# A change to a kernel

A Trainium2 kernel in raw Bass. Each change is traced through the code before it is run; then its result is given, and at the end why.

## The inputs

From the reference program:

~~~python
D_MODEL = 1024
BATCH = 1
SEQ = 256
DEPTH = 1
D_RNN = 1024
RNN_BLOCKS = 16
RNN_BLOCK = D_RNN // RNN_BLOCKS
CONV_W = 4
RGLRU_C = 8.0
N_HEADS = 8
HEAD_DIM = 64
V_DIM = 2 * HEAD_DIM
ATT_QK = N_HEADS * 2 * HEAD_DIM
ATT_V = N_HEADS * V_DIM
Q_BLOCK = 128
N_BRANCH = 2
D_IN = 2 * D_RNN + 2 * ATT_QK + ATT_V + N_BRANCH * D_MODEL
NUM_BUCKETS = 32
MAX_EXACT = NUM_BUCKETS // 2
MAX_DISTANCE = 128
N_EXPERTS = 32
TOP_K = 4
D_FF = D_MODEL
SWIGLU_LIMIT = 7.0
SWIGLU_ALPHA = 1.702
MOE_BLOCK = 128
EPS = 1e-6
NEG_INF = -1e30
kernel_name = 'hybrid_rglru_diffattn_moe_block'
_drawn_inputs = setup_inputs
def setup_inputs(seed: int = 0) -> dict:
    key = jax.random.key(seed)
    ks = jax.random.split(key, 32)
    L = DEPTH
    def nrm(k, shape, scale):
        return jax.random.normal(k, shape, jnp.float32) * scale
    a0 = jax.random.uniform(ks[9], (L, D_RNN), jnp.float32, 0.9, 0.999)
    return {
        'x': nrm(ks[0], (BATCH, SEQ, D_MODEL), 1.0),
        'norm_mix_g': 1.0 + nrm(ks[1], (L, D_MODEL), 0.05),
        'w_in': nrm(ks[2], (L, D_MODEL, D_IN), D_MODEL ** -0.5),
        'conv_w': nrm(ks[3], (L, CONV_W, D_RNN), CONV_W ** -0.5),
        'conv_b': nrm(ks[4], (L, D_RNN), 0.02),
        'w_rg_a': nrm(ks[5], (L, RNN_BLOCKS, RNN_BLOCK, RNN_BLOCK), RNN_BLOCK ** -0.5),
        'b_rg_a': nrm(ks[6], (L, RNN_BLOCKS, RNN_BLOCK), 0.02),
        'w_rg_x': nrm(ks[7], (L, RNN_BLOCKS, RNN_BLOCK, RNN_BLOCK), RNN_BLOCK ** -0.5),
        'b_rg_x': nrm(ks[8], (L, RNN_BLOCKS, RNN_BLOCK), 0.02),
        'lru_lambda': jnp.log(a0) - jnp.log1p(-a0),
        'diff_lambda_q1': nrm(ks[10], (L, HEAD_DIM), 0.1),
        'diff_lambda_k1': nrm(ks[11], (L, HEAD_DIM), 0.1),
        'diff_lambda_q2': nrm(ks[12], (L, HEAD_DIM), 0.1),
        'diff_lambda_k2': nrm(ks[13], (L, HEAD_DIM), 0.1),
        'subln_g': 1.0 + nrm(ks[14], (L, V_DIM), 0.05),
        'rel_bias_table': nrm(ks[15], (NUM_BUCKETS, N_HEADS), 0.3),
        'w_proj_rnn': nrm(ks[16], (L, D_RNN, D_MODEL), D_RNN ** -0.5),
        'w_proj_att': nrm(ks[17], (L, ATT_V, D_MODEL), ATT_V ** -0.5),
        'w_out': nrm(ks[18], (L, D_MODEL, D_MODEL), D_MODEL ** -0.5),
        'norm_ffn_g': 1.0 + nrm(ks[19], (L, D_MODEL), 0.05),
        'w_router': nrm(ks[20], (L, D_MODEL, N_EXPERTS), D_MODEL ** -0.5),
        'b_router': nrm(ks[21], (L, N_EXPERTS), 0.01),
        'w_gate_e': nrm(ks[22], (L, N_EXPERTS, D_MODEL, D_FF), D_MODEL ** -0.5),
        'b_gate_e': nrm(ks[23], (L, N_EXPERTS, D_FF), 0.02),
        'w_up_e': nrm(ks[24], (L, N_EXPERTS, D_MODEL, D_FF), D_MODEL ** -0.5),
        'b_up_e': nrm(ks[25], (L, N_EXPERTS, D_FF), 0.02),
        'w_down_e': nrm(ks[26], (L, N_EXPERTS, D_FF, D_MODEL), D_FF ** -0.5),
        'b_down_e': nrm(ks[27], (L, N_EXPERTS, D_MODEL), 0.02),
        'norm_final_g': 1.0 + nrm(ks[28], (D_MODEL,), 0.05),
    }
def setup_inputs(seed=0):
    import zlib
    import numpy as np
    out = dict(_drawn_inputs(seed))
    spreads = {}
    factors = {'b_rg_a': 20.541,
     'b_rg_x': 14.037,
     'diff_lambda_q1': 4.374,
     'b_gate_e': 6.717,
     'b_up_e': 8.0,
     'b_down_e': 6.354,
     'b_router': 2.73}
    for name, (base, spread) in spreads.items():
        noise = np.random.default_rng([zlib.crc32(name.encode()), seed]).standard_normal(out[name].shape)
        drawn = base * np.exp(spread * noise) if base else spread * noise
        out[name] = __import__('jax').numpy.asarray(drawn.astype(out[name].dtype))
    for name, factor in factors.items():
        out[name] = (out[name] * factor).astype(out[name].dtype)
    return out
~~~

## The kernel

This version passes the check below. Parts that the changes do not touch are left out, as marked.

~~~python
import math
from contextlib import ExitStack
import numpy as np
import concourse.bass as bass
from concourse import mybir
F32 = mybir.dt.float32
I32 = mybir.dt.int32
ALU = mybir.AluOpType
ACT = mybir.ActivationFunctionType
AX_X = mybir.AxisListType.X
P = 128
D = 1024
KC = D // P
T = 256
TT = T // P
H = 8
HD = 64
VD = 128
RB = 64
NBUCKET = 32
NE = 32
TOPK = 4
JB = 64
JOBS = 50
MORE = JOBS - NE
CH = 512
NQ = 2
KQ = KC // NQ
DIFFS = 384
EPS = 1e-6
NEG = -1e30
LIMIT = 7.0
SWIGLU_ALPHA = 1.702
RGLRU_C = 8.0
LAM_INIT = 0.8 - 0.6 * math.exp(-0.3 * 0)
GELU_A = 0.044715
GELU_B = math.sqrt(2.0 / math.pi)
V_CONVW, V_CONVB, V_BA, V_BX, V_LAM, V_SUB = 0, 32, 40, 48, 56, 64
NV = 65
MIX = ["xr", "v", "q", "k", "gr", "g0", "g1"]
COLUMN = {"xr": 0, "gr": D, "q": 2 * D, "k": 3 * D, "v": 4 * D, "g0": 5 * D, "g1": 6 * D}
STREAM = [(m, c) for m in MIX + ["prnn", "patt", "out"] for c in range(D // CH)]
UNITS = ([(m, c, b) for m, c in STREAM if m != "out" for b in range(2)]
         + [("out", c, t) for t in range(TT) for c in range(D // CH)])
def unit(name, n=0):
    return [i for i, (m, _, _) in enumerate(UNITS) if m == name][n]
def units_through(i):
    return max(u for u, (m, c, _) in enumerate(UNITS) if (m, c) == STREAM[i]) + 1
# ... lines 49 to 59 left out
        out[b, m] = 1.0
    return out
SIGNALS = """gain_loaded gain_turned gain_ready x_loaded_0 x_loaded_1 vectors_loaded
block_diagonals_cleared block_diagonals_loaded onehot_loaded
rel_loaded lambda_vectors_loaded bias_vector_stored bias_tile_loaded router_loaded ffn_norm_loaded
final_norm_loaded
bias_rows_loaded x_again_loaded out_stored
identity_ready constants_ready query_zeros_ready bias_rows_cleared gates_turned_cleared
down_biases_cleared job_tiles_cleared
x_squared x_ms x_std x_normed vectors_turned vectors_ready norm_turned norm_low_ready norm_high_ready
bias_vector_done bias_vector_ready lambda_sums_ready lambda_exps_ready softplus_in
softplus_exp softplus_ready conv_ready gates_done gates_out decay_ready multiplier_in
multiplier_ready scan_ready gelu_square gelu_in gelu_tanh rnn_ready
# ... lines 73 to 80 left out
JOB_SIGNALS = """selection gathered gather_out gather_turned input expert_onehot gate_done gate_clamped
sigmoid gate_ready up_done up_clamped activation weighted_selection scatter_turned scatter_ready
activation_turned activation_out down_done output_half_out output_out scattered_first scattered""".split()
def hybrid_block(nc, A, out):
    with ExitStack() as ctx:
        def sb(name, shape, dt=F32):
            return ctx.enter_context(nc.sbuf_tensor(name, shape, dt))
        def sem(name):
            return ctx.enter_context(nc.semaphore(name))
        WG = sb("w_gate_sb", [P, KC, D])
        WU = sb("w_up_sb", [P, KC, D])
        WD = sb("w_down_sb", [P, KC, D])
        wst = WD[:, :, :].rearrange("p a n -> p (a n)").rearrange("p (s k n) -> p s k n", s=2, k=KC)
        arena = sb("arena", [P, 12, 2048])
        def tile(n, a=KC, off=0, size=2048):
            return arena[:, n, off:off + size].rearrange("p (a b) -> p a b", a=a)
        hT = tile(0)
# ... lines 98 to 113 left out
        x2 = tile(10, TT)
        tb = tile(11)
        WG_ODD = arena[:, 0:4, :].rearrange("p a n -> p (a n)").rearrange("p (k n) -> p k n", k=KC)
        scat = arena[:, 4, 0:512].rearrange("p (h t n) -> p h t n", h=2, t=TT)
        sel = tile(4, TT, 512, TT * JB)
        selw = tile(4, TT, 640, TT * 2 * JB)
        ohb = arena[:, 4, 896:896 + JB]
        jcol = tile(4, TT, 1024, TT * JOBS)
        gcol = tile(4, TT, 1024 + TT * JOBS, TT * JOBS)
        ohj = arena[:, 4, 1280:1280 + JOBS]
        junk = arena[:, 4, 1408:1408 + CH]
        gfrow = arena[:, 5, 0:D]
        brow = arena[:, 6, :].rearrange("p (m n) -> p m n", m=2)
        h2 = tile(7, TT)
        hfT = tile(8)
        xg = arena[:, 8, 0:512]
        xgT = [tile(8, 4, 512, 512), tile(5, 4, D, 512)]
        gm, uc = arena[:, 8, 1024:1536], arena[:, 8, 1536:2048]
        g2row = arena[:, 9, 0:D]
        bdrow = arena[:, 9, D:2 * D]
# ... lines 134 to 136 left out
        def rt(off, *shape):
            ap = arena[:, 11, off:off + math.prod(shape)]
            return ap.rearrange("p (a b) -> p a b", a=shape[0]) if len(shape) == 2 else ap
        r_log, r_gt, r_eq, r_rank, r_exp = (rt(64 * n, TT, NE) for n in range(5))
        r_mask, r_gate = rt(320, TT, NE), rt(384, TT, NE)
        r_max, r_nmx, r_ngt, r_need = rt(448, TT, 8), rt(464, TT), rt(466, TT), rt(468, TT)
        r_sum, r_inv = rt(470, TT), rt(472, TT)
        r_logT = arena[0:NE, 11, 512:512 + T]
        gateT = arena[:, 11, 768:768 + T]
        inclT, slotT = arena[0:NE, 11, 1280:1280 + T], arena[0:NE, 11, 1536:1536 + T]
        novf, ends, starts = (arena[0:NE, 11, 1792 + n:1793 + n] for n in range(3))
        extra, pairs = arena[0:1, 11, 1796:1797], arena[0:1, 11, 1797:1798]
        block64, owork = arena[0:NE, 11, 1800:1800 + MORE], arena[0:NE, 11, 1820:1820 + MORE]
        under = arena[0:1, 11, 1840:1840 + MORE // 2]
        ident = sb("ident", [P, P])
        ones = sb("ones", [P, T])
        iota_slot = sb("iota_slot", [P, 2 * JB])
        iota_job = sb("iota_job", [NE, JOBS])
        tri = sb("tri", [NE, NE])
        ecol = sb("ecol", [NE, 1])
        gain = sb("gain", [KC, P])
        gainT = sb("gainT", [P, KC])
        pv = sb("pv", [NV, P])
        pvT = sb("pvT", [P, NV])
        sp = sb("sp", [P, 8, KC])
        wr = sb("wr", [P, KC, NE])
        brt = sb("brt", [NE, 1])
        rel = sb("rel", [NBUCKET + 1, H])
        lamv = sb("lamv", [P, 4, HD])
        lam = sb("lam", [P, 8])
        small = sb("small", [P, TT, 8])
        sc = sb("sc", [P, 2, 768])
        wm = sb("wm", [P, 384])
        wT = sb("wT", [P, 384])
        st = sb("st", [P, 2, 12])
        jobi = sb("jobi", [1, 64], I32)
        bank = [ctx.enter_context(nc.psum_tensor(f"bank{i}", [P, 512], F32)) for i in range(8)]
        def halves(ps):
            return ps[:, :].rearrange("p (a b) -> p a b", a=2)
        def quarters(ps):
            return ps[:, :].rearrange("p (a b) -> p a b", a=4)
        head_size = P * (DIFFS + 1)
        scratch = nc.dram_tensor("bias_scratch", (H, head_size), F32, kind="Internal").ap()
        s = {n: sem(n) for n in SIGNALS}
        job = {n: sem(f"job_{n}") for n in JOB_SIGNALS}
# ... lines 182 to 185 left out
        W_EXP = {"gate": (A["w_gate_e"], WG), "gate_odd": (A["w_gate_e"], WG_ODD), "up": (A["w_up_e"], WU), "down": (A["w_down_e"], WD)}
        def broadcast(a, shape):
            return bass.AP(a.tensor, a.offset, [[0, P], [1, shape]])
        block = ctx.enter_context(nc.Block())
        @block.sync
        def _(eng):
# ... lines 192 to 194 left out
            def chunk(i):
                m, c = STREAM[i]
                if m in COLUMN:
                    w, col = A["w_in"][0], COLUMN[m] + c * CH
                else:
                    w, col = A[{"prnn": "w_proj_rnn", "patt": "w_proj_att", "out": "w_out"}[m]][0], c * CH
                if i >= 2:
                    eng.wait_ge(s["unit_done"], units_through(i - 2))
                eng.dma_start(wst[:, i % 2], w[:, col:col + CH].rearrange("(k p) n -> p k n", p=P)
                              ).then_inc(chunk_loaded[i % 2], 16)
# ... lines 205 to 235 left out
            def expert_load(m, q, expert):
                w, place = W_EXP[m]
                rows = D // NQ
                src = w[0][expert, q * rows:(q + 1) * rows, :].rearrange("a (p k) n -> p (a k) n", p=P)
                eng.dma_start(place[:, q * KQ:(q + 1) * KQ, :], src).then_inc(loaded[m][q], 16)
            first_late = STREAM.index(("gr", 0))
            for i in range(3, len(STREAM)):
                chunk(i)
                if first_late <= i < first_late + NQ:
                    expert_load("gate", i - first_late, slice(0, 1))
                    expert_load("up", i - first_late, slice(0, 1))
                if i == STREAM.index(("patt", 1)):
                    eng.wait_ge(s["rnn_ready"], 1)
                    eng.wait_ge(s["att_ready"], 4)
                    for q in range(NQ):
                        expert_load("gate_odd", q, slice(1, 2))
                if i == STREAM.index(("prnn", 1)):
                    eng.wait_ge(s["head_done"], H)
                    for t in range(TT):
                        eng.dma_start(x2[:, t, :], A["x"][0, t * P:(t + 1) * P, :]).then_inc(s["x_again_loaded"], 16)
            eng.wait_ge(s["bias_rows_cleared"], 1)
            eng.dma_start(brow[0:NE, 0, :], A["b_gate_e"][0]).then_inc(s["bias_rows_loaded"], 16)
            eng.dma_start(brow[0:NE, 1, :], A["b_up_e"][0]).then_inc(s["bias_rows_loaded"], 16)
            eng.wait_ge(s["unit_done"], unit("patt", 3) + 1)
            eng.dma_start(g2row, broadcast(A["norm_ffn_g"], D)).then_inc(s["ffn_norm_loaded"], 16)
            eng.wait_ge(s["down_biases_cleared"], 1)
            eng.dma_start(bdrow[0:NE, :], A["b_down_e"][0]).then_inc(s["bias_rows_loaded"], 16)
            eng.wait_ge(s["unit_done"], len(UNITS))
            for q in range(NQ):
                expert_load("down", q, slice(0, 1))
            eng.dma_start(gfrow, broadcast(A["norm_final_g"], D)).then_inc(s["final_norm_loaded"], 16)
            eng.wait_ge(s["job_table_ready"], 1)
            def expert_of(n):
                e = eng.value_load(jobi[0:1, n:n + 1] if isinstance(n, int) else jobi[0:1, bass.ds(n, 1)], min_val=0, max_val=NE - 1)
                return bass.ds(e, 1)
            def matrix(place, m, expert, n, extra=0):
                for q in range(NQ):
                    if m == "down" and q == NQ - 1:
                        eng.wait_ge(job["down_done"], n + (extra + 1))
                    else:
                        signals = NQ - 1 if m == "down" else NQ
                        eng.wait_ge(used[m], n * signals + (extra * signals + q + 1))
                    expert_load(place, q, expert)
            last4 = eng.value_load(jobi[0:1, JOBS + 2:JOBS + 3], min_val=NE - 4, max_val=JOBS - 6)
# ... lines 280 to 295 left out
            for t in range(TT):
                for half, ready in enumerate((s["fin_low"], s["fin_high"])):
                    eng.wait_ge(ready, t + 1)
                    eng.dma_start(out[0, t * P:(t + 1) * P, half * CH:(half + 1) * CH],
                                  h2[:, t, half * CH:(half + 1) * CH]).then_inc(s["out_stored"], 16)
            eng.wait_ge(s["out_stored"], 16 * 2 * TT)
        @block.gpsimd
        def _(eng):
            eng.memset(ident[:, :], 0.0).then_inc(s["identity_ready"], 1)
            eng.wait_ge(s["identity_ready"], 1)
            eng.affine_select(out=ident[:, :], in_=ident[:, :], compare_op=ALU.not_equal, fill=1.0, base=0,
                              pattern=[[-1, P]], channel_multiplier=1).then_inc(s["identity_ready"], 1)
            eng.wait_ge(s["identity_ready"], 2)
            eng.memset(rel[NBUCKET:NBUCKET + 1, :], NEG).then_inc(s["constants_ready"], 1)
            eng.wait_ge(s["constants_ready"], 1)
            eng.memset(blkd[:, :, :], 0.0).then_inc(s["block_diagonals_cleared"], 1)
            eng.wait_ge(s["block_diagonals_cleared"], 1)
            eng.memset(ones[:, :], 1.0).then_inc(s["constants_ready"], 1)
            eng.wait_ge(s["constants_ready"], 2)
            eng.iota(iota_slot[:, :].rearrange("p (a b) -> p a b", a=2), [[0, 2], [1, JB]], base=1,
                     channel_multiplier=0, allow_small_or_imprecise_dtypes=True).then_inc(s["constants_ready"], 1)
            eng.wait_ge(s["constants_ready"], 3)
            eng.iota(iota_job[:, :], [[1, JOBS]], base=0, channel_multiplier=0,
                     allow_small_or_imprecise_dtypes=True).then_inc(s["constants_ready"], 1)
            eng.wait_ge(s["constants_ready"], 4)
            eng.iota(ecol[:, :], [[1, 1]], base=0, channel_multiplier=1,
                     allow_small_or_imprecise_dtypes=True).then_inc(s["constants_ready"], 1)
            eng.wait_ge(s["constants_ready"], 5)
            eng.memset(tri[:, :], 1.0).then_inc(s["constants_ready"], 1)
            eng.wait_ge(s["constants_ready"], 6)
            eng.affine_select(out=tri[:, :], in_=tri[:, :], compare_op=ALU.is_ge, fill=0.0, base=0,
                              pattern=[[1, NE]], channel_multiplier=-1).then_inc(s["constants_ready"], 1)
            eng.wait_ge(s["constants_ready"], 7)
            eng.wait_ge(s["gates_done"], KC)
            eng.memset(qz[0][HD:P, :, :], 0.0).then_inc(s["query_zeros_ready"], 1)
            eng.wait_ge(s["query_zeros_ready"], 1)
            eng.memset(qz[1][0:HD, :, :], 0.0).then_inc(s["query_zeros_ready"], 1)
            eng.wait_ge(s["scores_ready"], H)
            eng.memset(gateT, 0.0).then_inc(s["gates_turned_cleared"], 1)
            eng.wait_ge(s["gates_turned_cleared"], 1)
            eng.wait_ge(s["unit_done"], unit("prnn", 3) + 1)
            eng.memset(brow[:, :, :], 0.0).then_inc(s["bias_rows_cleared"], 1)
            eng.wait_ge(s["bias_rows_cleared"], 1)
            eng.wait_ge(s["unit_done"], unit("patt", 3) + 1)
            eng.memset(bdrow, 0.0).then_inc(s["down_biases_cleared"], 1)
            eng.wait_ge(s["down_biases_cleared"], 1)
            eng.wait_ge(s["merged"], 4)
            eng.memset(ohj, 0.0).then_inc(s["job_tiles_cleared"], 1)
        @block.scalar
        def _(eng):
            for t in range(TT):
                eng.wait_ge(s[f"x_loaded_{t}"], 16)
                eng.activation(tile(2 + t)[:, 0:4, :].rearrange("p a b -> p (a b)"), hn[:, t, :], ACT.Square,
                               scale=D ** -0.5, accum_out=small[:, t, 0:1]).then_inc(s["x_squared"], 1)
                eng.wait_ge(s["x_ms"], t + 1)
# ... lines 351 to 408 left out
            def exps(h):
                b = h % 2
                eng.wait_ge(s["scores_ready"], h + 1)
                for n, (o, w) in enumerate(((0, 256), (256, 256), (512, 128), (640, 128))):
                    eng.activation(sc[:, b, o:o + w], sc[:, b, o:o + w], ACT.Exp, bias=st[:, b, n:n + 1],
                                   accum_out=st[:, b, 4 + n:5 + n]).then_inc(s["exps_done"], 1)
            def weights_out(h):
                if h >= 1:
                    eng.wait_ge(s["head_done"], h)
                eng.wait_ge(s["weights_turned"], h + 1)
                eng.activation(wT[:, :], bank[5][:, 0:384], ACT.Copy).then_inc(s["weights_out"], 1)
            def head_out(h):
                eng.wait_ge(s["head_done"], h + 1)
                eng.activation(oT[:, h, :], bank[6][:, 0:T], ACT.Copy
                               ).then_inc(s["head_out"], 1)
# ... lines 424 to 440 left out
            eng.activation(orr[:, :, :], orr[:, :, :], ACT.Sqrt).then_inc(s["heads_std"], 1)
            def squares(ready, squared, first):
                for n in range(first, first + 2):
                    t, c = divmod(n, 2)
                    eng.wait_ge(ready, n + 1)
                    if n > 0:
                        eng.wait_ge(squared, n)
                    eng.activation(junk, x2[:, t, c * CH:(c + 1) * CH], ACT.Square, scale=D ** -0.5,
                                   accum_out=small[:, t, c:c + 1]).then_inc(squared, 1)
            def norm(t, name, done):
                eng.wait_ge(s[f"{name}_ms"], t + 1)
                eng.activation(small[:, t, 3:4], small[:, t, 2:3], ACT.Sqrt).then_inc(s[f"{name}_std"], 1)
                eng.wait_ge(s[f"{name}_gained"], t + 1)
                eng.wait_ge(s[f"{name}_inverse"], t + 1)
                eng.activation(h2[:, t, CH:D], h2[:, t, CH:D], ACT.Copy, scale=small[:, t, 4:5]).then_inc(done, 1)
            def exps_of_logits(t):
                eng.wait_ge(s["top_ready"], t + 1)
                eng.activation(r_exp[:, t, :], r_log[:, t, :], ACT.Exp, bias=r_nmx[:, t:t + 1]
                               ).then_inc(s["route_exps"], 1)
            eng.wait_ge(s["merged"], 4)
            for t in range(TT):
                squares(s["mixed"], s["mixed_squared"], 2 * t)
                norm(t, "mixed", s["ffn_high"])
                if t == 1:
                    eng.activation(st[:, 0, 0:1], ones[:, 0:1], ACT.Exp)
                eng.wait_ge(s["ffn_turned"], 2 * t + 1)
                eng.activation(hfT[:, 0:4, t * P:(t + 1) * P], quarters(bank[2 + 2 * t]), ACT.Copy
                               ).then_inc(s["ffn_low_out"], 1)
            for t in range(TT):
                exps_of_logits(t)
            eng.activation(st[:, 0, 0:1], ones[:, 0:1], ACT.Sigmoid)
            eng.wait_ge(s["gates_turned_cleared"], 1)
            eng.wait_ge(s["weight_turned"], 1)
# ... lines 474 to 482 left out
            def one_job(j, parity):
# ... lines 484 to 494 left out
                eng.activation(scat[0:JB, parity], turned[0:JB], ACT.Copy)
                eng.activation(scat[JB:P, 1 - parity], turned[JB:P], ACT.Copy).then_inc(job["scatter_ready"], 1)
                eng.wait_ge(job["activation_turned"], j + 2)
                eng.activation(avT, quarters(bank[1]), ACT.Copy).then_inc(job["activation_out"], 1)
                eng.wait_ge(job["down_done"], j + 1)
                eng.activation(ys[1 - parity][JB:P], bank[3][JB:P, :], ACT.Copy).then_inc(job["output_half_out"], 1)
                eng.activation(ys[parity][0:JB], bank[3][0:JB, :], ACT.Copy).then_inc(job["output_out"], 1)
            with eng.Fori(0, jobs, 2) as j:
                one_job(j, 0)
# ... lines 504 to 509 left out
        def _(eng):
            count = [0]
            def link(ins):
                count[0] += 1
                ins.then_inc(dve_order, 1)
                eng.wait_ge(dve_order, count[0])
# ... lines 516 to 567 left out
                    def tap(w):
                        return pvT[:, V_CONVW + w * KC + c:V_CONVW + w * KC + c + 1]
# ... lines 570 to 636 left out
            def gated(u):
                m, c, b = UNITS[u]
                f = 4 * c + 2 * b
                g = iT if m == "prnn" else rT
                eng.wait_ge(s["unit_done"], u + 1)
                ins = eng.scalar_tensor_tensor(out=g[:, f:f + 2, :], in0=g[:, f:f + 2, :], scalar=1.0,
                                               in1=halves(bank[u % 2]), op0=ALU.add, op1=ALU.mult)
                ins.then_inc(s["projection_out"], 1)
                if m == "patt":
                    eng.wait_ge(s["projection_out"], u + 1 - unit("prnn"))
                    eng.tensor_tensor(iT[:, f:f + 2, :], iT[:, f:f + 2, :], rT[:, f:f + 2, :], ALU.add
                                      ).then_inc(s["merged"], 1)
# ... lines 649 to 656 left out
            for n in range(4):
                two = slice(2 * n, 2 * n + 2)
                link(eng.reciprocal(orr[:, two, :], orr[:, two, :]))
                eng.scalar_tensor_tensor(out=yaT[:, two, :], in0=oT[:, two, :], scalar=lam[:, 6:7], in1=orr[:, two, :],
                                         op0=ALU.mult, op1=ALU.mult).then_inc(s["att_ready"], 1)
                if n == 1:
                    gated(unit("prnn", 2))
            for u in range(unit("prnn", 3), unit("patt", 3) + 1):
                gated(u)
            eng.wait_ge(s["x_again_loaded"], 16 * TT)
            def norm(t, name, gain, done):
                eng.tensor_tensor(h2[:, t, :], x2[:, t, :], gain, ALU.mult).then_inc(s[f"{name}_gained"], 1)
                eng.wait_ge(s[f"{name}_squared"], 2 * t + 2)
                eng.tensor_scalar(small[:, t, 2:3], small[:, t, 0:1], small[:, t, 1:2], EPS, ALU.add, ALU.add
                                  ).then_inc(s[f"{name}_ms"], 1)
                eng.wait_ge(s[f"{name}_std"], t + 1)
                eng.reciprocal(small[:, t, 4:5], small[:, t, 3:4]).then_inc(s[f"{name}_inverse"], 1)
                eng.wait_ge(s[f"{name}_inverse"], t + 1)
                eng.wait_ge(s[f"{name}_gained"], t + 1)
                eng.tensor_scalar(h2[:, t, 0:CH], h2[:, t, 0:CH], small[:, t, 4:5], None, ALU.mult).then_inc(done, 1)
            for t in range(TT):
                for c in range(2):
                    u = unit("out", 2 * t + c)
                    eng.wait_ge(s["unit_done"], u + 1)
                    part = x2[:, t, c * CH:(c + 1) * CH]
                    eng.scalar_tensor_tensor(out=part, in0=bank[u % 2][:, :], scalar=0.5, in1=part, op0=ALU.mult,
                                             op1=ALU.add).then_inc(s["mixed"], 1)
                    if (t, c) == (1, 0):
                        eng.wait_ge(s["ffn_turned"], 2)
                        eng.tensor_copy(hfT[:, 4:8, 0:P], quarters(bank[3])).then_inc(s["ffn_high_out"], 1)
                if t == 0:
                    eng.wait_ge(s["ffn_norm_loaded"], 16)
                eng.wait_ge(s["mixed"], 2 * t + 2)
                norm(t, "mixed", g2row, s["ffn_low"])
            def top(t):
                eng.wait_ge(s["logits_done"], t + 1)
                link(eng.tensor_copy(r_log[:, t, :], bank[2 + t][:, 0:NE]))
                link(eng.max(r_max[:, t, :], r_log[:, t, :]))
                eng.tensor_scalar(r_nmx[:, t:t + 1], r_max[:, t, 0:1], -1.0, None, ALU.mult
                                  ).then_inc(s["top_ready"], 1)
# ... lines 697 to 714 left out
            def logits_in(t):
                eng.wait_ge(s["logits_turned"], t + 1)
                eng.tensor_scalar(r_logT[:, t * P:(t + 1) * P], bank[6 + t][0:NE, 0:P], brt[:, 0:1], None, ALU.add
                                  ).then_inc(s["logits_biased"], 1)
# ... lines 719 to 743 left out
            def select(n):
                for t in range(TT):
                    ins = eng.tensor_scalar(sel[:, t, :], iota_slot[:, 0:JB], jcol[:, t, n], None, ALU.is_equal)
                ins.then_inc(job["selection"], 1)
            def expert_onehot(n):
                eng.tensor_scalar(ohb, ones[:, 0:JB], ohj[:, n], None, ALU.mult).then_inc(job["expert_onehot"], 1)
            eng.wait_ge(s["slot_columns_ready"], 1)
            select(slice(0, 1))
            eng.wait_ge(s["ends_done"], 1)
            eng.tensor_copy(extra, bank[3][0:1, 1:2])
            link(eng.tensor_copy(ends, bank[3][0:NE, 0:1]))
            link(eng.tensor_tensor(starts, ends, novf, ALU.subtract))
            more = iota_job[:, 0:MORE]
            eng.tensor_copy(ohj[0:NE, 0:NE], ident[0:NE, 0:NE])
            link(eng.tensor_scalar(owork, more, ends, None, ALU.is_lt))
            link(eng.scalar_tensor_tensor(out=ohj[0:NE, NE:JOBS], in0=more, scalar=starts, in1=owork, op0=ALU.is_ge,
                                          op1=ALU.mult))
            link(eng.tensor_scalar(owork, more, starts, -float(JB), ALU.subtract, ALU.mult))
            eng.scalar_tensor_tensor(out=block64, in0=owork, scalar=-float(JB), in1=ohj[0:NE, NE:JOBS],
                                     op0=ALU.add, op1=ALU.mult).then_inc(s["jobs_ready"], 1)
            eng.sem_inc(job["activation"], 1)
            eng.sem_inc(job["up_clamped"], 1)
            expert_onehot(slice(0, 1))
            evens = iota_job[0:1, 0:MORE].rearrange("p (a b) -> p a b", b=2)[:, :, 0]
            link(eng.tensor_scalar(under, evens, extra, None, ALU.is_lt))
# ... lines 769 to 774 left out
            eng.tensor_copy(gcol, bank[3][:, TT * MORE:TT * (MORE + JOBS)].rearrange("p (t n) -> p t n", t=TT))
            eng.tensor_copy(jobi[0:1, 0:JOBS], bank[3][0:1, 256:256 + JOBS]).then_inc(s["job_table_ready"], 1)
            eng.wait_ge(s["job_table_ready"], 1)
            jobs = eng.value_load(jobi[0:1, JOBS:JOBS + 1], min_val=NE, max_val=JOBS - 2)
# ... lines 779 to 800 left out
            for t in range(TT):
                for h in range(2):
                    eng.wait_ge(job["scattered_first"] if t == 0 else job["scattered"], jobs + h)
                    part = x2[:, t, h * CH:(h + 1) * CH]
                    eng.tensor_tensor(part, bank[4 + 2 * t + h][:, :], part, ALU.add).then_inc(s["result_ready"], 1)
# ... lines 806 to 808 left out
        def _(eng):
# ... lines 810 to 812 left out
            def turn(src, t, ready, turned):
                for half in range(2):
                    eng.wait_ge(ready[half], t + 1)
                    for c in range(4):
                        f = 4 * half + c
                        ins = eng.transpose(bank[2 + 2 * t + half][:, c * P:(c + 1) * P], src[:, t, f * P:(f + 1) * P],
                                            ident[:, :])
                    ins.then_inc(turned, 1)
# ... lines 821 to 879 left out
            def scores(h):
                if h == 0:
                    eng.wait_ge(s["unit_out"], unit("k", 3) + 1)
                if h >= 1:
                    eng.wait_ge(s["scores_ready"], h)
                for n in range(2):
                    eng.matmul(bank[2 + h % 2][:, n * T:(n + 1) * T], qz[n][:, h, P:T], kT[:, h, :],
                               start=True, stop=True)
                for n in range(2):
                    ins = eng.matmul(bank[4][:, n * P:(n + 1) * P], qz[n][:, h, 0:P], kT[:, h, 0:P], start=True, stop=True)
                ins.then_inc(s["scores_done"], 1)
            def turn_weights(h):
                eng.wait_ge(s["weights_ready"], h + 1)
                if h >= 1:
                    eng.wait_ge(s["weights_out"], h)
                eng.transpose(bank[5][:, 0:P], wm[:, 256:384], ident[:, :])
                eng.transpose(bank[5][:, P:2 * P], wm[:, 0:P], ident[:, :])
                eng.transpose(bank[5][:, 2 * P:3 * P], wm[:, P:2 * P], ident[:, :]).then_inc(s["weights_turned"], 1)
            def head(h):
                eng.wait_ge(s["weights_out"], h + 1)
                if h >= 1:
                    eng.wait_ge(s["head_out"], h)
                v = [vS[:, t, h * VD:(h + 1) * VD] for t in range(TT)]
                eng.matmul(bank[6][:, 0:P], v[0], wT[:, 0:P], start=True, stop=True)
                eng.matmul(bank[6][:, P:T], v[0], wT[:, P:T], start=True, stop=False)
                eng.matmul(bank[6][:, P:T], v[1], wT[:, T:T + P], start=False, stop=True
                           ).then_inc(s["head_done"], 1)
# ... lines 907 to 924 left out
            def logits(t):
                eng.wait_ge(s["ffn_low_out"], t + 1)
                eng.wait_ge(s["ffn_high_out"], t + 1)
                for k in range(KC):
                    ins = eng.matmul(bank[6 + t][0:NE, 0:P], wr[:, k, :], hfT[:, k, t * P:(t + 1) * P],
                                     start=(k == 0), stop=(k == KC - 1))
                ins.then_inc(s["logits_turned"], 1)
            def turn_logits(t):
                eng.wait_ge(s["logits_biased"], t + 1)
                eng.transpose(bank[2 + t][:, 0:NE], r_logT[:, t * P:(t + 1) * P], ident[0:NE, 0:NE]
                              ).then_inc(s["logits_done"], 1)
# ... lines 936 to 945 left out
            def keep_warm(n):
                for _ in range(n):
                    eng.matmul(bank[7][:, 0:T], ones[:, 0:P], ones[:, :], start=True, stop=True)
            keep_warm(2)
            eng.wait_ge(s["mixed"], 4)
            for ready, src, ps, turned in (("mask_ready", r_mask, bank[0], "mask_turned"),
                                           ("weight_ready", r_gate, bank[1], "weight_turned")):
                for t in range(TT):
                    eng.wait_ge(s[ready], t + 1)
                    ins = eng.transpose(ps[0:NE, t * P:(t + 1) * P], src[:, t, :], ident[:, :])
                ins.then_inc(s[turned], 1)
# ... lines 957 to 962 left out
            def open_sum(n):
                t, h = divmod(n, 2)
                eng.matmul(bank[4 + n][:, :], gateT[:, t * P:(t + 1) * P], bdrow[:, h * CH:(h + 1) * CH],
                           start=True, stop=True, skip_group_check=True)
            eng.wait_ge(s["overflow_ready"], 1)
            eng.wait_ge(s["constants_ready"], 7)
            eng.matmul(bank[3][0:NE, 0:1], tri[:, :], novf, start=True, stop=True)
            eng.matmul(bank[3][0:1, 1:2], ones[0:NE, 0:1], novf, start=True, stop=True).then_inc(s["ends_done"], 1)
            def pair(ps, lhsT, w, swap=0, **flags):
                for h in range(2):
                    b = h ^ swap
                    ins = eng.matmul(ps[b * JB:(b + 1) * JB, :], lhsT, w[:, h * CH:(h + 1) * CH], **flags)
                return ins
            def block_of(turned, k):
                return turned[:, k % 4, (k // 4) * JB:(k // 4 + 1) * JB]
            def gather():
                for t in range(TT):
                    ins = pair(bank[2], sel[:, t, :], h2[:, t, :], start=(t == 0), stop=(t == TT - 1))
                ins.then_inc(job["gathered"], 1)
            def every_fourth(src, c):
                return src.rearrange("s (p c) -> s c p", c=KQ)[:, c, :]
            def turn_gather():
                for c in range(4):
                    ins = eng.transpose(bank[2][:, c * P:(c + 1) * P], every_fourth(xg, c), ident[:, :])
                ins.then_inc(job["gather_turned"], 1)
# ... lines 988 to 1008 left out
            def contraction(m, parity, ps, row, w, arrived, count, ready, between=None, n=None):
                for q in range(NQ):
                    eng.wait_ge(arrived[q], count)
                    for k in range(q * KQ, (q + 1) * KQ):
                        if k == KC - 2 and between is not None:
                            between()
                        ins = pair(ps, block_of(xgT[parity], k), w[:, k, :], start=(k == 0), stop=False)
                    ins.then_inc(used[m], 1)
                if n is not None:
                    eng.wait_ge(job["expert_onehot"], n)
                pair(ps, ohb, brow[:, row, :], start=False, stop=True).then_inc(job[ready], 1)
            def gate(n, parity, count, between=None):
                eng.wait_ge(job["input"], n)
                place = ("gate", "gate_odd")[parity]
                contraction("gate", parity, bank[0], 0, (WG, WG_ODD)[parity], loaded[place], count, "gate_done", between,
                            n)
            def one_job(j, parity, next_count=None):
                def turn_next():
                    eng.wait_ge(job["gather_out"], j + 2)
                    turn_gather()
                def turn_activation():
                    eng.wait_ge(job["activation"], j + 2)
                    for c in range(4):
                        ins = eng.transpose(bank[1][:, c * P:(c + 1) * P], every_fourth(av, c), ident[:, :])
                    ins.then_inc(job["activation_turned"], 1)
# ... lines 1034 to 1046 left out
                for q in range(NQ):
                    eng.wait_ge(loaded["down"][q], j * 16 + 16)
                    for k in range(q * KQ, (q + 1) * KQ):
                        ins = pair(bank[3], block_of(avT, k), WD[:, k, :], swap=parity, start=(k == 0), stop=(k == KC - 1))
                    ins.then_inc(used["down"] if q < NQ - 1 else job["down_done"], 1)
                if next_count is not None:
                    eng.wait_ge(job["input"], j + 2)
                    eng.wait_ge(job["selection"], j + 3)
                    gather()
                if parity == 1:
                    eng.wait_ge(job["scatter_ready"], j + 1)
                    eng.wait_ge(job["output_half_out"], j + 1)
                    for t in range(TT):
                        for h in range(2):
                            if (t, h) == (0, 1):
                                eng.wait_ge(job["output_out"], j + 2)
                            ins = eng.matmul(bank[4 + 2 * t + h][:, :], scat[:, h, t, :], ys[h], start=False,
                                             stop=True, skip_group_check=True)
                            ins.then_inc(job["scattered_first"] if t == 0 else job["scattered"], 1)
            eng.wait_ge(s["bias_rows_loaded"], 48)
            open_sum(0)
            open_sum(1)
            gate(1, 0, 16)
            for n in range(2, 4):
                open_sum(n)
            eng.wait_ge(job["selection"], 2)
# ... lines 1073 to 1080 left out
_INS = ["x", "norm_mix_g", "w_in", "conv_w", "conv_b", "w_rg_a", "b_rg_a", "w_rg_x", "b_rg_x", "lru_lambda",
# ... lines 1082 to 1084 left out
def kernel(**inputs):
# ... lines 1086 to 1089 left out
    for name in _INS:
        a = np.ascontiguousarray(inputs[name])
        arrays[f"in_{name}"] = a
        args[name] = nc.dram_tensor(f"in_{name}", a.shape, mybir.dt.from_np(a.dtype), kind="ExternalInput").ap()
    arrays["in_bucket_onehot"] = bucket_onehot()
    args["bucket_onehot"] = nc.dram_tensor("in_bucket_onehot", (NBUCKET + 1, DIFFS), F32, kind="ExternalInput").ap()
    result = nc.dram_tensor("out_0", (1, T, D), F32, kind="ExternalOutput").ap()
# ... lines 1097 to 1100 left out
~~~

## The check

Each version is built for the chip and then run in the instruction-level simulator with its race detector on. The run must end, and the outputs must be finite and agree with the reference within bounds. A version can fail by a data race, a semaphore race, a deadlock, NaN or inf, wrong values, a read of memory that it has not written, or a refusal by the build. The simulator fills memory that was never written with NaN and refuses most reads of bytes that still belong to an earlier tile. The race detector takes semaphore waits and drains, with what follows from them, as order. Queue order serves between TensorE's matmuls and transposes, except in the row-tile case below; on another engine it does not order a compute instruction's write after an earlier compute instruction's read, whatever the distance. It also counts as data races, when nothing orders them, two engines on one PSUM bank and 32-partition quadrant, reads included; two matmuls from different row tiles of one tiling mode into one bank and quadrant; and two Pool instructions in which different Q7 cores both read or both write the same 16 partitions, the cores being counted from each operand's start partition. A wait on an engine's compute instruction covers its earlier compute instructions. Most reads of SBUF or PSUM bytes last written under another tensor's name are refused, padding included.

## Change 1, to the kernel above

~~~diff
--- before.py
+++ after.py
@@ -4,6 +4,7 @@
 import concourse.bass as bass
 from concourse import mybir
 F32 = mybir.dt.float32
+BF16 = mybir.dt.bfloat16
 I32 = mybir.dt.int32
 ALU = mybir.AluOpType
 ACT = mybir.ActivationFunctionType
@@ -63,7 +64,7 @@
 block_diagonals_cleared block_diagonals_loaded onehot_loaded
 rel_loaded lambda_vectors_loaded bias_vector_stored bias_tile_loaded router_loaded ffn_norm_loaded
 final_norm_loaded
-bias_rows_loaded x_again_loaded out_stored
+bias_rows_loaded bias_row_terms down_biases_loaded x_again_loaded out_stored
 identity_ready constants_ready query_zeros_ready bias_rows_cleared gates_turned_cleared
 down_biases_cleared job_tiles_cleared
 x_squared x_ms x_std x_normed vectors_turned vectors_ready norm_turned norm_low_ready norm_high_ready
@@ -117,13 +118,14 @@
         scat = arena[:, 4, 0:512].rearrange("p (h t n) -> p h t n", h=2, t=TT)
         sel = tile(4, TT, 512, TT * JB)
         selw = tile(4, TT, 640, TT * 2 * JB)
-        ohb = arena[:, 4, 896:896 + JB]
+        ohb = arena[:, 4, 896:896 + JB // 2].bitcast(BF16)
         jcol = tile(4, TT, 1024, TT * JOBS)
         gcol = tile(4, TT, 1024 + TT * JOBS, TT * JOBS)
         ohj = arena[:, 4, 1280:1280 + JOBS]
         junk = arena[:, 4, 1408:1408 + CH]
         gfrow = arena[:, 5, 0:D]
         brow = arena[:, 6, :].rearrange("p (m n) -> p m n", m=2)
+        brest = tile(7, 2)
         h2 = tile(7, TT)
         hfT = tile(8)
         xg = arena[:, 8, 0:512]
@@ -144,15 +146,16 @@
         r_logT = arena[0:NE, 11, 512:512 + T]
         gateT = arena[:, 11, 768:768 + T]
         inclT, slotT = arena[0:NE, 11, 1280:1280 + T], arena[0:NE, 11, 1536:1536 + T]
-        novf, ends, starts = (arena[0:NE, 11, 1792 + n:1793 + n] for n in range(3))
-        extra, pairs = arena[0:1, 11, 1796:1797], arena[0:1, 11, 1797:1798]
-        block64, owork = arena[0:NE, 11, 1800:1800 + MORE], arena[0:NE, 11, 1820:1820 + MORE]
+        novf, novf3, ends, starts = (arena[0:3 * NE if n else NE, 11, 1792 + n:1793 + n] for n in range(4))
+        extra, pairs = arena[0:1, 11, 1797:1798], arena[0:1, 11, 1798:1799]
+        block64, owork = arena[0:NE, 11, 1800:1800 + MORE], arena[0:3 * NE, 11, 1820:1820 + MORE]
         under = arena[0:1, 11, 1840:1840 + MORE // 2]
         ident = sb("ident", [P, P])
         ones = sb("ones", [P, T])
         iota_slot = sb("iota_slot", [P, 2 * JB])
-        iota_job = sb("iota_job", [NE, JOBS])
-        tri = sb("tri", [NE, NE])
+        iota_job = sb("iota_job", [3 * NE, JOBS])
+        tri = sb("tri", [NE, 3, NE])
+        same = sb("same", [NE, 3, NE])
         ecol = sb("ecol", [NE, 1])
         gain = sb("gain", [KC, P])
         gainT = sb("gainT", [P, KC])
@@ -166,6 +169,7 @@
         lam = sb("lam", [P, 8])
         small = sb("small", [P, TT, 8])
         sc = sb("sc", [P, 2, 768])
+        bpart = sc[:, :, :].rearrange("p a n -> p (a n)")[:, 0:D].bitcast(BF16).rearrange("p (m n) -> p m n", m=2)
         wm = sb("wm", [P, 384])
         wT = sb("wT", [P, 384])
         st = sb("st", [P, 2, 12])
@@ -254,12 +258,14 @@
                     for t in range(TT):
                         eng.dma_start(x2[:, t, :], A["x"][0, t * P:(t + 1) * P, :]).then_inc(s["x_again_loaded"], 16)
             eng.wait_ge(s["bias_rows_cleared"], 1)
-            eng.dma_start(brow[0:NE, 0, :], A["b_gate_e"][0]).then_inc(s["bias_rows_loaded"], 16)
-            eng.dma_start(brow[0:NE, 1, :], A["b_up_e"][0]).then_inc(s["bias_rows_loaded"], 16)
+            for copy in range(3):
+                rows = slice(copy * NE, (copy + 1) * NE)
+                eng.dma_start(brow[rows, 0, :], A["b_gate_e"][0]).then_inc(s["bias_rows_loaded"], 16)
+                eng.dma_start(brow[rows, 1, :], A["b_up_e"][0]).then_inc(s["bias_rows_loaded"], 16)
             eng.wait_ge(s["unit_done"], unit("patt", 3) + 1)
             eng.dma_start(g2row, broadcast(A["norm_ffn_g"], D)).then_inc(s["ffn_norm_loaded"], 16)
             eng.wait_ge(s["down_biases_cleared"], 1)
-            eng.dma_start(bdrow[0:NE, :], A["b_down_e"][0]).then_inc(s["bias_rows_loaded"], 16)
+            eng.dma_start(bdrow[0:NE, :], A["b_down_e"][0]).then_inc(s["down_biases_loaded"], 16)
             eng.wait_ge(s["unit_done"], len(UNITS))
             for q in range(NQ):
                 expert_load("down", q, slice(0, 1))
@@ -321,10 +327,13 @@
             eng.iota(ecol[:, :], [[1, 1]], base=0, channel_multiplier=1,
                      allow_small_or_imprecise_dtypes=True).then_inc(s["constants_ready"], 1)
             eng.wait_ge(s["constants_ready"], 5)
-            eng.memset(tri[:, :], 1.0).then_inc(s["constants_ready"], 1)
+            eng.memset(tri[:, :, :], 1.0)
+            eng.memset(same[:, :, :], 0.0).then_inc(s["constants_ready"], 1)
             eng.wait_ge(s["constants_ready"], 6)
-            eng.affine_select(out=tri[:, :], in_=tri[:, :], compare_op=ALU.is_ge, fill=0.0, base=0,
-                              pattern=[[1, NE]], channel_multiplier=-1).then_inc(s["constants_ready"], 1)
+            eng.affine_select(out=same[:, :, :], in_=same[:, :, :], compare_op=ALU.not_equal, fill=1.0, base=0,
+                              pattern=[[0, 3], [1, NE]], channel_multiplier=-1)
+            eng.affine_select(out=tri[:, :, :], in_=tri[:, :, :], compare_op=ALU.is_ge, fill=0.0, base=0,
+                              pattern=[[0, 3], [1, NE]], channel_multiplier=-1).then_inc(s["constants_ready"], 1)
             eng.wait_ge(s["constants_ready"], 7)
             eng.wait_ge(s["gates_done"], KC)
             eng.memset(qz[0][HD:P, :, :], 0.0).then_inc(s["query_zeros_ready"], 1)
@@ -341,6 +350,21 @@
             eng.wait_ge(s["down_biases_cleared"], 1)
             eng.wait_ge(s["merged"], 4)
             eng.memset(ohj, 0.0).then_inc(s["job_tiles_cleared"], 1)
+            eng.wait_ge(s["att_ready"], 4)
+            eng.wait_ge(s["bias_rows_loaded"], 16 * 6)
+            eng.tensor_copy(bpart, brow).then_inc(s["bias_row_terms"], 1)
+            eng.wait_ge(s["bias_row_terms"], 1)
+            eng.tensor_tensor(brest[NE:2 * NE], brow[NE:2 * NE], bpart[NE:2 * NE], ALU.subtract)
+            eng.tensor_tensor(brest[2 * NE:3 * NE], brow[2 * NE:3 * NE], bpart[2 * NE:3 * NE], ALU.subtract
+                              ).then_inc(s["bias_row_terms"], 1)
+            eng.wait_ge(s["bias_row_terms"], 2)
+            eng.tensor_copy(bpart[NE:2 * NE], brest[NE:2 * NE])
+            eng.tensor_copy(bpart[2 * NE:3 * NE], brest[2 * NE:3 * NE]).then_inc(s["bias_row_terms"], 1)
+            eng.wait_ge(s["bias_row_terms"], 3)
+            eng.tensor_tensor(brest[2 * NE:3 * NE], brest[2 * NE:3 * NE], bpart[2 * NE:3 * NE], ALU.subtract
+                              ).then_inc(s["bias_row_terms"], 1)
+            eng.wait_ge(s["bias_row_terms"], 4)
+            eng.tensor_copy(bpart[2 * NE:3 * NE], brest[2 * NE:3 * NE]).then_inc(s["bias_row_terms"], 1)
         @block.scalar
         def _(eng):
             for t in range(TT):
@@ -751,15 +775,18 @@
             select(slice(0, 1))
             eng.wait_ge(s["ends_done"], 1)
             eng.tensor_copy(extra, bank[3][0:1, 1:2])
-            link(eng.tensor_copy(ends, bank[3][0:NE, 0:1]))
-            link(eng.tensor_tensor(starts, ends, novf, ALU.subtract))
-            more = iota_job[:, 0:MORE]
-            eng.tensor_copy(ohj[0:NE, 0:NE], ident[0:NE, 0:NE])
+            eng.tensor_copy(novf3, bank[3][0:3 * NE, 2:3])
+            link(eng.tensor_copy(ends, bank[3][0:3 * NE, 0:1]))
+            link(eng.tensor_tensor(starts, ends, novf3, ALU.subtract))
+            more = iota_job[0:3 * NE, 0:MORE]
+            for copy in range(3):
+                rows = slice(copy * NE, (copy + 1) * NE)
+                eng.tensor_copy(ohj[rows, 0:NE], ident[rows, rows])
             link(eng.tensor_scalar(owork, more, ends, None, ALU.is_lt))
-            link(eng.scalar_tensor_tensor(out=ohj[0:NE, NE:JOBS], in0=more, scalar=starts, in1=owork, op0=ALU.is_ge,
+            link(eng.scalar_tensor_tensor(out=ohj[0:3 * NE, NE:JOBS], in0=more, scalar=starts, in1=owork, op0=ALU.is_ge,
                                           op1=ALU.mult))
-            link(eng.tensor_scalar(owork, more, starts, -float(JB), ALU.subtract, ALU.mult))
-            eng.scalar_tensor_tensor(out=block64, in0=owork, scalar=-float(JB), in1=ohj[0:NE, NE:JOBS],
+            link(eng.tensor_scalar(owork[0:NE], more[0:NE], starts[0:NE], -float(JB), ALU.subtract, ALU.mult))
+            eng.scalar_tensor_tensor(out=block64, in0=owork[0:NE], scalar=-float(JB), in1=ohj[0:NE, NE:JOBS],
                                      op0=ALU.add, op1=ALU.mult).then_inc(s["jobs_ready"], 1)
             eng.sem_inc(job["activation"], 1)
             eng.sem_inc(job["up_clamped"], 1)
@@ -966,7 +993,10 @@
                            start=True, stop=True, skip_group_check=True)
             eng.wait_ge(s["overflow_ready"], 1)
             eng.wait_ge(s["constants_ready"], 7)
-            eng.matmul(bank[3][0:NE, 0:1], tri[:, :], novf, start=True, stop=True)
+            def copies(a):
+                return a[:, :, :].rearrange("p a b -> p (a b)")
+            eng.matmul(bank[3][0:3 * NE, 0:1], copies(tri), novf, start=True, stop=True)
+            eng.matmul(bank[3][0:3 * NE, 2:3], copies(same), novf, start=True, stop=True)
             eng.matmul(bank[3][0:1, 1:2], ones[0:NE, 0:1], novf, start=True, stop=True).then_inc(s["ends_done"], 1)
             def pair(ps, lhsT, w, swap=0, **flags):
                 for h in range(2):
@@ -1016,7 +1046,7 @@
                     ins.then_inc(used[m], 1)
                 if n is not None:
                     eng.wait_ge(job["expert_onehot"], n)
-                pair(ps, ohb, brow[:, row, :], start=False, stop=True).then_inc(job[ready], 1)
+                pair(ps, ohb, bpart[:, row, :], start=False, stop=True).then_inc(job[ready], 1)
             def gate(n, parity, count, between=None):
                 eng.wait_ge(job["input"], n)
                 place = ("gate", "gate_odd")[parity]
@@ -1063,7 +1093,8 @@
                             ins = eng.matmul(bank[4 + 2 * t + h][:, :], scat[:, h, t, :], ys[h], start=False,
                                              stop=True, skip_group_check=True)
                             ins.then_inc(job["scattered_first"] if t == 0 else job["scattered"], 1)
-            eng.wait_ge(s["bias_rows_loaded"], 48)
+            eng.wait_ge(s["down_biases_loaded"], 16)
+            eng.wait_ge(s["bias_row_terms"], 5)
             open_sum(0)
             open_sum(1)
             gate(1, 0, 16)
~~~

### Trace

1. The hunks, in order:
- New dtype name `BF16`.
- New semaphores `bias_row_terms` and `down_biases_loaded`.
- `ohb` becomes a bf16 view of 32 fp32 columns, arena slot 4, columns 896 to 927. `brest = tile(7, 2)` is new.
- `novf, novf3, ends, starts` move to slot 11, columns 1792 to 1795, with 96 rows for the last three. `extra` and `pairs` are at 1797 and 1798. `owork` gets 96 rows.
- `iota_job` gets 96 rows, `tri` becomes [32, 3, 32], and `same` is new.
- `bpart` is a bf16 view [128, 2, 1024] of the first 1024 fp32 columns of `sc`.
- Sync makes six loads into `brow`, and `bdrow` gets its own semaphore.
- Pool fills `same` and `tri`, then builds `bpart` through `brest`.
- Vector reads `bank[3]` columns 0 and 2 on 96 rows and fills three copies of `ohj`.
- PE makes two 96-row matmuls into `bank[3]`, contracts with `bpart`, and waits for 16 and 5.

2. Do the small columns of slot 11 collide? `novf` is 1792, `novf3` 1793, `ends` 1794, `starts` 1795, `extra` 1797, `pairs` 1798. `block64` is 1800 to 1817, `owork` 1820 to 1837, `under` 1840 to 1848. They are disjoint.

3. Are the Pool constants ordered? `memset(tri)` and `memset(same)` write different tensors, both from partition 0, so each Q7 core keeps its own partitions. The increment to 6 sits on the second memset, and a wait on it covers the first. The two `affine_select` instructions follow `wait_ge(s["constants_ready"], 6)`. PE waits for 7, which is on the later select and covers `same` too. For `same`, the value is -p + j with `not_equal`, so 1.0 is filled at j = p in each of three copies, which is the identity. That closes.

4. Are the `bank[3]` matmuls legal? The stationary operand is [32, 96], the moving one [32, 1], and the output is 96 partitions by 1 column. Columns 0, 2 and 1 each form one closed group with `start=True`, and nothing accumulates across them, so a bit clear by a later `start` loses no data. Vector reads after `wait_ge(s["ends_done"], 1)`, which is on the last matmul. Columns 0 and 2 were written on rows 0 to 95 before the copies to `ends` and `novf3`.

5. Is `novf3` ready for `starts`? The copy to `novf3` has no link of its own, but the next instruction is `link(eng.tensor_copy(ends, ...))`. A wait on that one covers the earlier ones, so `ends` and `novf3` are both ordered before the subtraction. The three unlinked copies to `ohj[rows, 0:NE]` touch columns 0 to 31, while the later op writes 32 to 49. The copies read `ident[rows, rows]`, diagonal blocks of the 128-square identity, which is correct for each copy.

6. Are `iota_job` rows equal? Its `channel_multiplier=0` gives 0 to 49 in every one of the 96 rows. `more[0:NE]` and `owork[0:NE]` keep the old 32-row arithmetic for `block64`.

7. Do the load counts close? Six DMAs of 16 give 96, and Pool waits for `16 * 6`. That is the full total, so partial completions cannot meet it. `bdrow` makes one load, and PE waits for 16. The `brow` loads follow `bias_rows_cleared`, which waits for the `prnn` units. Rows 96 to 127 stay zero from the memset.

8. Is `bpart` free and finite? 1024 fp32 columns hold 2048 bf16 values, the [2, 1024] shape. Pool waits for `att_ready` of 4, a vector result after all heads; printed `exps` on `sc` belong to the heads. Every partition of `bpart` is written by the first full copy, rows 96 to 127 with zeros. PE reads it after `wait_ge(s["bias_row_terms"], 5)`. `scores_in` and `weights_in` are partly left out, so no guess is made about them.

9. Are the Pool steps of the split ordered? Value 1 follows the whole copy. Two subtractions on partitions 32 to 63 and 64 to 95 raise it to 2. Two copies raise it to 3, one subtraction to 4, one copy to 5. Each consumer has a wait on the preceding value; the Trainium skill's GPSIMD page warns that consecutive Pool instructions are no barrier between cores. The two instructions of a pair use disjoint partitions. The values are also right: rows 0 to 31 hold the high term, 32 to 63 the second and 64 to 95 the third, all selected by three copies of the one-hot in `ohb`.

10. Who else uses the bytes of `brest`? `brest = tile(7, 2)` is `arena[:, 7, 0:2048]`, and `h2 = tile(7, TT)` with `TT = 2` is exactly the same range. Pool writes `brest` on partitions 32 to 95, reads it for `bpart`, and does this after `merged` 4, `att_ready` 4 and `bias_rows_loaded` 96.

11. When does Vector write `h2`? In `norm(0, "mixed", ...)`: `eng.tensor_tensor(h2[:, t, :], x2[:, t, :], gain, ALU.mult)`, over all 128 partitions. The waits before it in its loop are `unit_done` for out units 0 and 1, `ffn_norm_loaded` 16 and `mixed` 2. None names `bias_row_terms`. `norm(1)` writes the other half after `unit_done` for out units 2 and 3, `mixed` 4 and `ffn_turned` 2. ScalarE then scales `h2[:, t, CH:D]` after `mixed_gained`, again with no wait on Pool.

12. Could an indirect chain order them? The out units need `merged` and the weight chunks from sync. Sync's `bias_rows_cleared` and `down_biases_cleared` come from Pool before `ohj` is cleared, hence before the first `brest` write. `job_tiles_cleared` also precedes it. The only increments after `brest` use are on `bias_row_terms`, and the only consumer outside Pool is PE's wait just before `open_sum(0)`. That stands after the turning of `h2`, the logits and routing, so it cannot order the first write of `h2`. In the other direction, Pool waits on nothing that follows an `h2` write.

13. The overlap is concrete as well. Once `merged` reaches 4, PE runs the out units and Vector soon writes `h2`. Pool first copies 2048 elements per partition, then subtracts 2048 twice, and so on. Pool may subtract into the normalised `h2`, or Vector may overwrite the remainder. Either schedule leaves unordered writes to arena slot 7, partitions 32 to 95.

14. Ranking: the missing order between Pool on `brest` and Vector and ScalarE on `h2` holds on every schedule and arises before the expert jobs. Wrong values in `h2` or in the bias terms would be a consequence and come later. No build limit or blocking wait was found. The forecast is a data race on arena slot 7.

Verdict before the run: it fails with a data race (chance of passing: 4 in 100).

### Result

The version was refused by the build.

~~~text
AssertionError: ran out of SBUF while allocating tensor jobi (dt.int32[1, 64]); need 256B, have 32B (base=229312, top=229344)
  line 1128, in kernel: hybrid_block(nc, args, result)
  line 176, in hybrid_block: jobi = sb("jobi", [1, 64], I32)
  line 88, in sb: return ctx.enter_context(nc.sbuf_tensor(name, shape, dt))
~~~

## Trying a fix

The message says that `jobi` needs 256 bytes per partition from base 229312, while the top is 229344, so 32 remain and 224 are missing. The change widens `tri` from 32 to 96 fp32 columns, 256 bytes more, and adds `same`, 3 * 32 * 4 = 384. Without these 640 bytes `jobi` would end at 228928. `iota_job` gains only rows. A repair must free at least 224 bytes: `same` merely repeats the identity, so three matmuls can read `ident[0:NE, 0:NE]` into partitions 0, 32 and 64, and `same` goes. Behind the build waits the overlap of steps 10 to 13: `brest` shares slot 7 with `h2`. No printed line reads `brow` after the first copy to `bpart` except the split, so the remainders can be formed in `brow`.

~~~diff
--- before.py
+++ after.py
@@ -126,5 +126,5 @@
         gfrow = arena[:, 5, 0:D]
         brow = arena[:, 6, :].rearrange("p (m n) -> p m n", m=2)
-        brest = tile(7, 2)
+        brest = brow
         h2 = tile(7, TT)
         hfT = tile(8)
@@ -156,5 +156,4 @@
         iota_job = sb("iota_job", [3 * NE, JOBS])
         tri = sb("tri", [NE, 3, NE])
-        same = sb("same", [NE, 3, NE])
         ecol = sb("ecol", [NE, 1])
         gain = sb("gain", [KC, P])
@@ -328,9 +327,6 @@
                      allow_small_or_imprecise_dtypes=True).then_inc(s["constants_ready"], 1)
             eng.wait_ge(s["constants_ready"], 5)
-            eng.memset(tri[:, :, :], 1.0)
-            eng.memset(same[:, :, :], 0.0).then_inc(s["constants_ready"], 1)
+            eng.memset(tri[:, :, :], 1.0).then_inc(s["constants_ready"], 1)
             eng.wait_ge(s["constants_ready"], 6)
-            eng.affine_select(out=same[:, :, :], in_=same[:, :, :], compare_op=ALU.not_equal, fill=1.0, base=0,
-                              pattern=[[0, 3], [1, NE]], channel_multiplier=-1)
             eng.affine_select(out=tri[:, :, :], in_=tri[:, :, :], compare_op=ALU.is_ge, fill=0.0, base=0,
                               pattern=[[0, 3], [1, NE]], channel_multiplier=-1).then_inc(s["constants_ready"], 1)
@@ -997,5 +993,6 @@
                 return a[:, :, :].rearrange("p a b -> p (a b)")
             eng.matmul(bank[3][0:3 * NE, 0:1], copies(tri), novf, start=True, stop=True)
-            eng.matmul(bank[3][0:3 * NE, 2:3], copies(same), novf, start=True, stop=True)
+            for copy in range(3):
+                eng.matmul(bank[3][copy * NE:(copy + 1) * NE, 2:3], ident[0:NE, 0:NE], novf, start=True, stop=True)
             eng.matmul(bank[3][0:1, 1:2], ones[0:NE, 0:1], novf, start=True, stop=True).then_inc(s["ends_done"], 1)
             def pair(ps, lhsT, w, swap=0, **flags):
~~~

Removing 384 bytes places `jobi` at 228928 to 229184, below 229344. The wait for `constants_ready` 7 also covers `ident`, and all three small matmuls use one row tile and separate output quadrants. The split in `brow` keeps its waits between dependent Pool steps and leaves `h2` alone. The remaining risks are left-out uses of `sc`, `tri` or `brow`, and the handling of bf16 views, none of which the run has reached yet. A pass is more likely than not. Chance of passing: 77 in 100.

The patched version passed the check.

The run confirms that `jobi` fits, and that the split in `brow` passes with the rest of the change; no chip ran it. The patch cures both faults and adds no wait. It gives up only the fp32 rows 32 to 95 of `brow`. The move of `brest` was not tested alone. The forecast's "none of which the run has reached yet" is too wide: the refused build had already made the `ohb` and `bpart` views.

## Why change 1 failed

The deciding rule is that every allocation must end by the printed top. It comes from the message; the Trainium skill's page "SBUF — State Buffer" gives its scale, 224 KiB per partition less 16 KiB of descriptor scratch. Before the change, `tri` was 128 B per partition and `same` did not exist, which left 672 B before `jobi`. `iota_job` stays at 200 B, because rows cost nothing, and `bpart`, `brest` and `ohb` are views of bytes already held.

On a chip. The build refuses this version, so no program exists and nothing reaches a chip.

The trace in hindsight. Step 1 listed "`tri` becomes [32, 3, 32], and `same` is new", and step 3 checked only order and contents. No step added up space, yet step 14 said "No build limit or blocking wait was found."

The printed shapes give 196608 B for the three weight buffers and `arena`, and 16084 B for the other printed tensors before `jobi`: 212692 B. With `jobi` that is 212948 B against about 208 KiB, which leaves next to no room, before any rounding and any left-out tensor. The printed top, 229344, is 32 B below 224 KiB, 229376, which makes it tighter still. Rounding each of `iota_job`, `ecol`, `brt` and `pvT` up to 32 B would add 108 B; that granularity is an inference. A margin so thin called for the byte count.

The race of steps 10 to 13, `brest` and `h2` both being `tile(7, ...)`, follows from the printed lines but was not run; the build stopped first. The patched version does not have it: `brest = brow` keeps the remainders in slot 6. Step 14 ranked that race ahead of a refusal that comes before any run.

To carry over. When a change widens the free dimension of an SBUF tensor or adds one in a kernel whose printed buffers nearly fill the partition, add up the bytes per partition, scratch and likely rounding included, before tracing races. Extra rows up to 128 cost nothing, extra columns do.
